# A change to a kernel

A Trainium2 kernel in Tile. Each change is traced through the code before it is run; then its result is given, and at the end why.

## The inputs

From the reference program:

~~~python
D_MODEL = 1024
BATCH = 1
SEQ = 512
DEPTH = 2
PLE_DIM = 256
N_MIXERS = 2
N_FOX_LAYERS = (DEPTH + 1) // 2
N_DIL_LAYERS = DEPTH // 2
FOX_HEADS = 16
FOX_HEAD_DIM = D_MODEL // FOX_HEADS
FOX_WIDTH = FOX_HEADS * FOX_HEAD_DIM
FOX_IN = 4 * FOX_WIDTH + FOX_HEADS
QUERY_BLOCK = 128
FORGET_BIAS_CENTER = 2.0
DIL_PATTERN = ((128, 1), (512, 4), (2048, 16))
DIL_GROUPS = len(DIL_PATTERN)
DIL_HEADS_PER_GROUP = 8
DIL_HEAD_DIM = D_MODEL // DIL_HEADS_PER_GROUP
DIL_HEADS = DIL_GROUPS * DIL_HEADS_PER_GROUP
DIL_QKV = DIL_HEADS * DIL_HEAD_DIM
DIL_WIDTH = DIL_HEADS_PER_GROUP * DIL_HEAD_DIM
DIL_IN = 3 * DIL_QKV + DIL_WIDTH
ALIBI_MAX_EXP = 8.0
RMS_EPS = 1e-6
kernel_name = "fox_dilated_hybrid_trunk"
_drawn_inputs = setup_inputs
def setup_inputs(seed: int = 0) -> dict:
    key = jax.random.key(seed)
    ks = jax.random.split(key, 14)
    f32 = jnp.float32
    nrm = lambda k, shape, fan_in: jax.random.normal(k, shape, f32) * fan_in ** -0.5
    return {
        "x": jax.random.normal(ks[0], (BATCH, SEQ, D_MODEL), f32),
        "p": jax.random.normal(ks[1], (DEPTH, BATCH, SEQ, PLE_DIM), f32),
        "fox_norm": 1.0 + 0.02 * jax.random.normal(ks[2], (N_FOX_LAYERS, D_MODEL), f32),
        "fox_w_in": nrm(ks[3], (N_FOX_LAYERS, D_MODEL, FOX_IN), D_MODEL),
        "fox_b_f": FORGET_BIAS_CENTER + 0.5 * jax.random.normal(ks[4], (N_FOX_LAYERS, FOX_HEADS), f32),
        "fox_w_out": nrm(ks[5], (N_FOX_LAYERS, FOX_WIDTH, D_MODEL), FOX_WIDTH),
        "dil_norm": 1.0 + 0.02 * jax.random.normal(ks[6], (N_DIL_LAYERS, D_MODEL), f32),
        "dil_w_in": nrm(ks[7], (N_DIL_LAYERS, D_MODEL, DIL_IN), D_MODEL),
        "dil_w_out": nrm(ks[8], (N_DIL_LAYERS, DIL_WIDTH, D_MODEL), DIL_WIDTH),
        "ple_w_up": nrm(ks[9], (DEPTH, PLE_DIM, D_MODEL), PLE_DIM),
        "ple_w_gate": nrm(ks[10], (DEPTH, D_MODEL, D_MODEL), D_MODEL),
        "final_norm": 1.0 + 0.02 * jax.random.normal(ks[11], (D_MODEL,), f32),
    }
def setup_inputs(seed=0):
    import zlib
    import numpy as np
    out = dict(_drawn_inputs(seed))
    spreads = {}
    factors = {'fox_norm': 7.237, 'dil_norm': 8.0, 'final_norm': 2.831}
    for name, (base, spread) in spreads.items():
        noise = np.random.default_rng([zlib.crc32(name.encode()), seed]).standard_normal(out[name].shape)
        drawn = base * np.exp(spread * noise) if base else spread * noise
        out[name] = __import__('jax').numpy.asarray(drawn.astype(out[name].dtype))
    for name, factor in factors.items():
        out[name] = (out[name] * factor).astype(out[name].dtype)
    return out
~~~

## The kernel

This version passes the check below. Parts that the changes do not touch are left out, as marked.

~~~python
from collections import deque
from contextlib import ExitStack
import concourse.bass as bass
import concourse.tile as tile
from concourse import mybir
from concourse._compat import with_exitstack
F32 = mybir.dt.float32
F32R = mybir.dt.float32r
I32 = mybir.dt.int32
AF = mybir.ActivationFunctionType
OP = mybir.AluOpType
PS = bass.MemoryType.PSUM
P, T, D, KT, NB = 128, 512, 1024, 8, 4
# ... lines 14 to 16 left out
def f32(ap):
    return ap.bitcast(F32)
@with_exitstack
def trunk_kernel(ctx, tc, x, p, fox_norm, fox_w_in, fox_b_f, fox_w_out, dil_norm, dil_w_in,
                 dil_w_out, ple_w_up, ple_w_gate, final_norm, out):
    nc = tc.nc
    PE, ACT, DVE, POOL, SP = nc.tensor, nc.scalar, nc.vector, nc.gpsimd, nc.sync
# ... lines 24 to 30 stand in the diff
        return f"{s}_{uid[0]}"
# ... lines 32 to 38 stand in the diff
        def add(self, w, k0, nk, c0, cw, pad=0):
            self.items.append((w, k0, nk, c0, cw, pad))
            return len(self.items) - 1
        def _load(self, i):
            w, k0, nk, c0, cw, pad = self.items[i]
            t = base.tile([P, nk, pad or cw], F32, tag="wraw", bufs=self.RAW, name=nm("wraw"))
            if pad:
                POOL.memset(t, 0.0)
            src = w[k0 * P:(k0 + nk) * P, c0:c0 + cw].rearrange("(k p) c -> p k c", p=P)
            SP.dma_start(t[:, :, :cw], src)
            self.raw[i] = t
        def _split(self, i):
            t = self.raw.pop(i)
            hi = base.tile(list(t.shape), F32R, tag="whi", bufs=self.SPLIT, name=nm("whi"))
            lo = base.tile(list(t.shape), F32R, tag="wlo", bufs=self.SPLIT, name=nm("wlo"))
            ACT.activation(hi, t, AF.Copy)
            DVE.tensor_tensor(lo, t, f32(hi), OP.subtract)
            self.parts[i] = (hi, lo)
        def prefetch(self, n):
            while self.nd < min(n, len(self.items)):
                self._load(self.nd)
                self.nd += 1
        def get(self, i):
            assert i == self.nu, (i, self.nu)
            self.nu += 1
            e = i + 1 + self.EARLY
            while self.ns < min(e, len(self.items)):
                self.prefetch(self.ns + 1)
                self._split(self.ns)
                self.ns += 1
            self.prefetch(i + 1 + self.AHEAD)
            return self.parts.pop(i)
    ws = Stream()
    fw, dw = fox_w_in[0], dil_w_in[0]
    def tok_granules(w, c0, nk=KT):
# ... lines 74 to 79 stand in the diff
    g_q, g_k, g_z = [], [], []
    for i in range(8):
        g_q.append(feat_granule(fw, i * P))
# ... lines 83 to 89 stand in the diff
    for hf in range(2):
        for g in range(3):
            g_dv[hf, g] = tok_granules(dw, 6144 + g * 1024 + hf * 512)
        for j in range(4 * hf, 4 * hf + 4):
            for g in range(3):
                g_dq[j, g] = feat_granule(dw, g * 1024 + j * P)
                g_dk[j, g] = feat_granule(dw, 3072 + g * 1024 + j * P)
            g_dz[j] = feat_granule(dw, 9216 + j * P)
    g_do = [tok_granules(dil_w_out[0], c * 512) for c in range(2)]
    g_g1 = [tok_granules(ple_w_gate[1], c * 512) for c in range(2)]
    class Side:
        def __init__(self):
            self.q, self.t, self.gens = deque(), 0, deque()
        def push(self, fn, lag=0):
            self.q.append((self.t + lag, fn))
        def tick(self, n=1.0):
            self.t += 1
            while self.q and self.q[0][0] <= self.t:
                self.q.popleft()[1]()
        def flush(self):
# ... lines 110 to 146 stand in the diff
        return a[:, k, :].rearrange("p (i r) -> p i r", r=4)[:, :, r]
    flip = [0]
    def feature_rows(act, granule, evac):
        wh, wl = ws.get(granule)
        t = bank(flip[0])
        flip[0] ^= 1
        for k in range(KT):
            xh, xl = act[0][:, k, :], act[1][:, k, :]
            PE.matmul(t, wh[:, k, :], xh, start=(k == 0), stop=False)
            PE.matmul(t, wh[:, k, :], xl, start=False, stop=False)
            PE.matmul(t, wl[:, k, :], xh, start=False, stop=(k == KT - 1))
            if k % 2 == 1:
                if k == KT - 1:
                    evac(t)
                yield
    def split_out(hi, lo, src):
# ... lines 163 to 170 stand in the diff
                           pattern=[[-1, P]], channel_multiplier=1)
    def act_pair(name):
        hi = base.tile([P, KT, T], F32R, tag="acthi", bufs=2, name=nm(name))
        lo = base.tile([P, KT, T], F32R, tag="actlo", bufs=2, name=nm(name))
        return hi, lo
    tb = [0]
    def transpose_to(act, k0, b, src):
        t = bank(4 + tb[0])
        tb[0] ^= 1
        for i in range(4):
            PE.transpose(t[:, i * P:(i + 1) * P], src[:, i * P:(i + 1) * P], ident)
        tv = t.rearrange("p (k n) -> p k n", k=4)
        split_out(act[0][:, k0:k0 + 4, b * P:(b + 1) * P],
                  act[1][:, k0:k0 + 4, b * P:(b + 1) * P], tv)
    def load_gain(g, pool, name):
        t = pool.tile([P, D], F32, tag="gain", bufs=1, name=nm(name))
        ACT.dma_start(t, bass.AP(tensor=g.tensor, offset=g.offset, ap=[[0, P], [1, D]]))
        return t
    def rstd_of(pool, ss):
# ... lines 190 to 195 stand in the diff
        for _ in range(3):
            DVE.scalar_tensor_tensor(t, y, xh, y, OP.mult, OP.mult)
            DVE.scalar_tensor_tensor(y, t, 1.5, y, OP.add, OP.mult)
# ... lines 199 to 218 stand in the diff
            for c in range(2):
                square_sum(sp, xs[b][:, c * 512:(c + 1) * 512], ss[:, c:c + 1])
            rstd = rstd_of(sp, ss)
# ... lines 222 to 242 stand in the diff
    POOL.affine_select(out=wide[:, 384:512], in_=wide[:, 384:512], compare_op=OP.is_ge, fill=BIG,
                       base=0, pattern=[[-1, P]], channel_multiplier=1)
    q1, q2, k1, k2 = ([fp.tile([P, T], F32R, name=f"{n}{s}") for s in "ab"]
                      for n in ("q1", "q2", "k1", "k2"))
    for s in range(2):
        o = 64 * (1 - s)
        DVE.memset(f32(q2[s])[o:o + 64], 0.0)
# ... lines 250 to 260 stand in the diff
    def f_evac(t):
        with tc.tile_pool(name="gate", bufs=1) as gp:
            u, e, w, l = (gp.tile([16, T], F32, name=nm("f")) for _ in range(4))
            ACT.activation(u, t[:16], AF.Identity, bias=bf)
            DVE.scalar_tensor_tensor(e, u, -1.0, u, OP.mult, OP.max)
            ACT.activation(e, e, AF.Exp, scale=-1.0)
            DVE.tensor_scalar(w, e, 1.0, None, OP.add)
            ACT.activation(l, w, AF.Ln)
            DVE.scalar_tensor_tensor(e, w, 1.0, e, OP.subtract, OP.subtract)
            ACT.activation(w, l, AF.Exp, scale=-1.0)
            DVE.tensor_tensor(e, e, w, OP.mult)
            DVE.tensor_tensor(l, l, e, OP.subtract)
            DVE.scalar_tensor_tensor(l, u, 0.0, l, OP.min, OP.subtract)
            DVE.tensor_tensor_scan(u, l, l, 0.0, OP.add, OP.bypass)
            ACT.activation(cc[:16], u, AF.Copy)
            DVE.tensor_tensor(cc[64:80], u, f32(cc[:16]), OP.subtract)
            ACT.preload_act_table_set("exp_and_others")
    drive(feature_rows(xnT, g_f, f_evac))
    drive(token_rows(xnT, range(4), g_v[1], blk, v_evac(1)))
    def q_evac(t):
        for s in range(2):
            a, o = 64 * s, 64 * (1 - s)
# ... lines 283 to 308 stand in the diff
            st["p"].append(pt)
            off = 0
            for b in range(NB):
                n = (b + 1) * P
                t = bank(2 + b % 2)
                nn = max(n, 256)
                PE.matmul(t[:, :nn], q1[s][:, b * P:(b + 1) * P], k1[s][:, :nn], start=True, stop=False)
                PE.matmul(t[:, :nn], q2[s][:, b * P:(b + 1) * P], k2[s][:, :nn], start=False, stop=True)
                DVE.tensor_tensor_reduce(out=pt[:, off:off + n], in0=t[:, :n], in1=wide[:, 512 - n:],
                                         scale=1.0, scalar=3e38, op0=OP.add, op1=OP.min,
# ... lines 319 to 333 stand in the diff
        for s in range(2):
            pt = st["p"][s]
            for grp in ((0,), (1,), (2, 3)):
                t = bank(4 + tb[0])
                tb[0] ^= 1
                n = 0
                for kb in grp:
                    for qb in range(kb, NB):
                        o = qb * (qb + 1) // 2 * P + kb * P
# ... lines 343 to 353 stand in the diff
                q0 = min(kb, 2) * P
# ... lines 355 to 470 stand in the diff
    POOL.affine_select(out=m0, in_=m0, compare_op=OP.is_ge, fill=BIG, base=P, pattern=[[-1, 256]],
                       channel_multiplier=1)
    POOL.affine_select(out=m0, in_=m0, compare_op=OP.is_ge, fill=BIG, base=0, pattern=[[1, 256]],
                       channel_multiplier=-1)
    POOL.iota(d1, pattern=[[-4, P]], base=0, channel_multiplier=4, allow_small_or_imprecise_dtypes=True)
    POOL.memset(m1, 0.0)
    POOL.affine_select(out=m1, in_=m1, compare_op=OP.is_ge, fill=BIG, base=0, pattern=[[-1, P]],
                       channel_multiplier=1)
    POOL.memset(m2, BIG)
    for n in range(32):
        POOL.affine_select(out=m2, in_=m2, compare_op=OP.not_equal, fill=0.0, base=-4 * n,
                           pattern=[[-1, P]], channel_multiplier=1)
    slope = lambda g, j: 2.0 ** (-8.0 * (g * 8 + j + 1) / 24)
    scale = 128 ** -0.5
    ozT2 = act_pair("ozT2")
    st_dram = {}
    def dil_scores(j, st):
        bias0 = dp.tile([P, 256], F32, tag="bias0", bufs=1, name=nm("bias0"))
        bias1 = dp.tile([P, 256], F32, tag="bias1", bufs=1, name=nm("bias1"))
        DVE.scalar_tensor_tensor(bias0, d0, slope(0, j), m0, OP.mult, OP.add)
        DVE.scalar_tensor_tensor(bias1[:, :P], d1, slope(1, j), m1, OP.mult, OP.add)
# ... lines 492 to 499 stand in the diff
            t = bank(2 + h)
            for b in (2 * h, 2 * h + 1):
                c0 = P if b == 0 else 0
                o = (b % 2) * 256
                PE.matmul(t[:, o + c0:o + 256], q[0][:, b * P:(b + 1) * P],
                          k[0][:, max(b - 1, 0) * P:(b + 1) * P], start=True, stop=True)
            for b in (2 * h, 2 * h + 1):
                c0 = P if b == 0 else 0
# ... lines 508 to 516 stand in the diff
            for r in (2 * h, 2 * h + 1):
                for g in (1, 2):
                    o = (r % 2) * 256 + (g - 1) * P
                    PE.matmul(t[:, o:o + P], q[g][:, r, :], k[g][:, r, :], start=True, stop=True)
            for r in (2 * h, 2 * h + 1):
# ... lines 522 to 551 stand in the diff
        for b in range(NB):
            c0 = P if b == 0 else 0
            DVE.tensor_scalar(p0[:, b, c0:], p0[:, b, c0:], w[:, 0, b:b + 1], None, OP.mult)
        for r in range(NB):
            DVE.tensor_scalar(p1[:, r, :], p1[:, r, :], w[:, 0, 4 + r:5 + r], None, OP.mult)
        yield
        yield
        pt0 = dp.tile([P, 8, P], F32, tag="pt0", bufs=1, name=nm("pt0"))
        pt1 = dp.tile([P, 8, P], F32, tag="pt1", bufs=1, name=nm("pt1"))
        for pp, pt, lo in ((p0, pt0, 1), (p1, pt1, 0)):
            for h in range(2):
                t = bank(4 + tb[0])
                tb[0] ^= 1
                first = lo if h == 0 else 0
                for n in range(first, 4):
                    m = 4 * h + n
                    PE.transpose(t[:, n * P:(n + 1) * P], pp[:, m // 2, (m % 2) * P:(m % 2 + 1) * P], ident)
                src = t[:, first * P:].rearrange("p (n q) -> p n q", q=P)
# ... lines 570 to 573 left out
                yield
        o0, o1 = bank(6), bank(7)
        for b in range(NB):
            cs = slice(b * P, (b + 1) * P)
            if b > 0:
                PE.matmul(o0[:, cs], v[0][:, b - 1, jc:jc + P], pt0[:, 2 * b, :], start=True, stop=False)
            PE.matmul(o0[:, cs], v[0][:, b, jc:jc + P], pt0[:, 2 * b + 1, :], start=(b == 0), stop=True)
        yield
        for r in range(NB):
            cs = slice(r * P, (r + 1) * P)
            for g in (1, 2):
                PE.matmul(o1[:, cs], v[g][:, r, jc:jc + P], pt1[:, 2 * r + g - 1, :],
                          start=(g == 1), stop=(g == 2))
        u = dp.tile([P, T], F32, tag="u", bufs=2, name=nm("u"))
        ACT.activation(u.rearrange("p (i r) -> p r i", r=4), o1.rearrange("p (r i) -> p r i", r=4), AF.Copy)
        DVE.tensor_tensor(u, o0, u, OP.add)
# ... lines 590 to 597 stand in the diff
        for g in range(3):
            def dv_evac(b, t, g=g, v=v):
                if b % 2:
# ... lines 601 to 610 stand in the diff
                for nme, gr, sc in (("q", g_dq, -scale), ("k", g_dk, 1.0)):
                    shape = [P, T] if g == 0 else [P, 4, P]
                    d = dp.tile(shape, F32, tag=f"{nme}{g}", bufs=1, name=nm(nme))
                    st[nme].append(d)
# ... lines 615 to 638 stand in the diff
def kernel(**inputs):
    import numpy as _np
    import concourse.bacc as _bacc
    import concourse.tile as _tile
    from concourse import mybir as _mybir
    from concourse.bass_utils import run_bass_kernel_spmd as _run
    nc = _bacc.Bacc("TRN2", target_bir_lowering=False, num_devices=1)
    arrays, args = {}, []
    for name in _INS:
        a = _np.ascontiguousarray(inputs[name])
        arrays[f"in_{name}_dram"] = a
        args.append(nc.dram_tensor(f"in_{name}_dram", a.shape, _mybir.dt.from_np(a.dtype), kind="ExternalInput").ap())
    for i, (shape, dtype) in enumerate(_OUTS):
        dt = _mybir.dt.from_np(_np.dtype(dtype))
        args.append(nc.dram_tensor(f"out_{i}_dram", shape, dt, kind="ExternalOutput").ap())
# ... lines 654 to 658 left out
~~~

## The check

Each version is built for the chip and then run in the instruction-level simulator with its race detector on. The run must end, and the outputs must be finite and agree with the reference within bounds. A version can fail by a data race, a semaphore race, a deadlock, NaN or inf, wrong values, a read of memory that it has not written, or a refusal by the build. The simulator fills memory that was never written with NaN and refuses most reads of bytes that still belong to an earlier tile. Tile gives a tile its slot at its first write; tiles of one tag take their slots in the order in which the code first writes them, while other ready work may be reordered; a deadlock over slots is found when the kernel is built. The race detector takes semaphore waits and drains, with what follows from them, as order. Queue order serves between TensorE's matmuls and transposes, except in the row-tile case below; on another engine it does not order a compute instruction's write after an earlier compute instruction's read, whatever the distance. It also counts as data races, when nothing orders them, two engines on one PSUM bank and 32-partition quadrant, reads included; two matmuls from different row tiles of one tiling mode into one bank and quadrant; and two Pool instructions in which different Q7 cores both read or both write the same 16 partitions, the cores being counted from each operand's start partition. A wait on an engine's compute instruction covers its earlier compute instructions. Most reads of SBUF or PSUM bytes last written under another tensor's name are refused, padding included.

## Change 1, to the kernel above

~~~diff
--- before.py
+++ after.py
@@ -24,7 +24,7 @@
     base = ctx.enter_context(tc.tile_pool(name="base", bufs=1))
     ps = ctx.enter_context(tc.tile_pool(name="ps", bufs=1, space=PS))
     dram = ctx.enter_context(tc.tile_pool(name="dram", bufs=1, space=bass.MemoryType.DRAM))
-    ctx.enter_context(tc.manual_schedule())
+    pass
     uid = [0]
     def nm(s):
         uid[0] += 1
@@ -32,7 +32,7 @@
     def bank(i):
         return ps.tile([P, 512], F32, tag=f"bank{i}", bufs=1, name=nm("ps"))
     class Stream:
-        RAW, SPLIT, AHEAD, EARLY = 3, 3, 3, 1
+        RAW, SPLIT, AHEAD, EARLY = 3, 5, 3, 1
         def __init__(self):
             self.items, self.raw, self.parts = [], {}, {}
             self.nd = self.ns = self.nu = 0
@@ -74,6 +74,7 @@
         return [ws.add(w, k, 2, c0, 512) for k in range(0, nk, 2)]
     def feat_granule(w, c0):
         return ws.add(w, 0, KT, c0, P)
+    g_up0 = [ws.add(ple_w_up[0], 0, 2, c * 512, 512) for c in range(2)]
     g_v = [tok_granules(fw, 2048)]
     g_f = ws.add(fw, 0, KT, 4096, 16, pad=P)
     g_v.append(tok_granules(fw, 2560))
@@ -83,7 +84,6 @@
         g_k.append(feat_granule(fw, 1024 + i * P))
         g_z.append(feat_granule(fw, 3072 + i * P))
     g_fo = [tok_granules(fox_w_out[0], c * 512) for c in range(2)]
-    g_up0 = [ws.add(ple_w_up[0], 0, 2, c * 512, 512) for c in range(2)]
     g_g0 = [tok_granules(ple_w_gate[0], c * 512) for c in range(2)]
     g_up1 = [ws.add(ple_w_up[1], 0, 2, c * 512, 512) for c in range(2)]
     g_dv, g_dq, g_dk, g_dz = {}, {}, {}, {}
@@ -110,37 +110,51 @@
             while self.q:
                 self.q.popleft()[1]()
     side = Side()
-    def drive(main, gen=None, rate=1.0):
-        acc = 0.0
-        for _ in main:
+    chain = deque()
+    def step(n=1):
+        for _ in range(n):
+            while chain:
+                try:
+                    next(chain[0])
+                    break
+                except StopIteration:
+                    chain.popleft()
+    def drive(main, steps=1):
+        for i, _ in enumerate(main):
             side.tick()
-            if gen is not None:
-                acc += rate
-                while acc >= 1.0:
-                    acc -= 1.0
-                    next(gen, None)
-    def finish(gen):
-        for _ in gen:
-            pass
-    def token_rows(act, banks, granules, lhs, evac, group=1, nk=KT):
+            step(steps if isinstance(steps, int) else steps[i])
+    def finish():
+        while chain:
+            step()
+    def token_rows(act, banks, granules, lhs, evac, group=1, nk=KT, halves=False):
         tiles = [None] * NB
         ng = len(granules)
         for g0 in range(0, ng, group):
-            parts = [(gi, *ws.get(granules[gi])) for gi in range(g0, g0 + group)]
+            parts = {}
             for b in range(NB):
                 if tiles[b] is None:
                     tiles[b] = bank(banks[b])
-                for gi, wh, wl in parts:
-                    for kk in range(2):
-                        k = 2 * gi + kk
-                        xh, xl = lhs(act[0], k, b), lhs(act[1], k, b)
-                        first, last = k == 0, k == nk - 1
-                        PE.matmul(tiles[b], xh, wh[:, kk, :], start=first, stop=False)
-                        PE.matmul(tiles[b], xh, wl[:, kk, :], start=False, stop=False)
-                        PE.matmul(tiles[b], xl, wh[:, kk, :], start=False, stop=last)
-                if g0 + group == ng:
-                    evac(b, tiles[b])
-                yield
+                end = g0 + group >= ng
+                cols = ((0, 256), (256, 512)) if halves and b == NB - 1 and end else ((0, 512),)
+                for c0, c1 in cols:
+                    for gi in range(g0, min(g0 + group, ng)):
+                        if gi not in parts:
+                            parts[gi] = ws.get(granules[gi])
+                        wh, wl = parts[gi]
+                        o = tiles[b][:, c0:c1]
+                        for kk in range(2):
+                            k = 2 * gi + kk
+                            xh, xl = lhs(act[0], k, b), lhs(act[1], k, b)
+                            first, last = k == 0, k == nk - 1
+                            PE.matmul(o, xh, wh[:, kk, c0:c1], start=first, stop=False)
+                            PE.matmul(o, xh, wl[:, kk, c0:c1], start=False, stop=False)
+                            PE.matmul(o, xl, wh[:, kk, c0:c1], start=False, stop=last)
+                        if gi == ng - 1:
+                            if len(cols) > 1:
+                                evac(b, o, c0, c1)
+                            else:
+                                evac(b, o)
+                        yield
     def blk(a, k, b):
         return a[:, k, b * P:(b + 1) * P]
     def residue(a, k, r):
@@ -163,8 +177,6 @@
         ACT.activation(hi, src, AF.Copy)
         DVE.tensor_tensor(lo, src, f32(hi), OP.subtract)
     ident = base.tile([P, P], F32, name="ident")
-    dist = base.tile([P, 256], F32, name="dist")
-    tmp0 = base.tile([P, 256], F32, name="tmp0")
     def consts():
         POOL.memset(ident, 0.0)
         POOL.affine_select(out=ident, in_=ident, compare_op=OP.not_equal, fill=1.0, base=0,
@@ -190,6 +202,8 @@
         w = pool.tile([P, 4], F32, tag="rstd", bufs=4, name=nm("rstd"))
         ms, xh, y, t = (w[:, i:i + 1] for i in range(4))
         DVE.tensor_tensor(ms, ss[:, 0:1], ss[:, 1:2], OP.add)
+        for i in range(2, ss.shape[1]):
+            DVE.tensor_tensor(ms, ms, ss[:, i:i + 1], OP.add)
         DVE.tensor_scalar(ms, ms, 1.0 / D, EPS, OP.mult, OP.add)
         DVE.tensor_scalar(xh, ms, -0.5, None, OP.mult)
         DVE.tensor_scalar(y.bitcast(I32), ms.bitcast(I32), -0.5, 1597463007.0, OP.mult, OP.add)
@@ -199,20 +213,44 @@
         return y
     def square_sum(pool, src, acc):
         j = pool.tile([P, 512], F32, tag="junk", bufs=1, name=nm("junk"))
-        ACT.activation(j, src, AF.Square, accum_out=acc)
+        ACT.activation(j[:, :src.shape[1]], src, AF.Square, accum_out=acc)
     fox = ExitStack()
     vp = fox.enter_context(tc.tile_pool(name="foxv", bufs=1))
     xnT = act_pair("xnT")
+    up_dram = [[dram.tile([P, D], F32, name=f"up{l}_dram{b}") for b in range(NB)] for l in range(2)]
+    h_dram = [dram.tile([P, D], F32, name=f"h_dram{b}") for b in range(NB)]
+    def load_p(L, pool):
+        pin = pool.tile([P, NB, 256], F32, tag="pin", bufs=1, name=nm("pin"))
+        for b in range(NB):
+            SP.dma_start(pin[:, b, :], p[L, 0, b * P:(b + 1) * P, :])
+        return pin
+    def up_rows(L, pool, pin, granules):
+        pT = [pool.tile([P, 2, T], F32R, tag=f"pT{i}", bufs=1, name=nm("pT")) for i in range(2)]
+        for k in range(2):
+            t = bank(4 + tb[0])
+            tb[0] ^= 1
+            for b in range(NB):
+                PE.transpose(t[:, b * P:(b + 1) * P], pin[:, b, k * P:(k + 1) * P], ident)
+            split_out(pT[0][:, k, :], pT[1][:, k, :], t)
+        for c in range(2):
+            def evac(b, t):
+                u = pool.tile([P, 512], F32, tag="upo", bufs=3, name=nm("upo"))
+                ACT.activation(u, t, AF.Copy, scale=0.5)
+                SP.dma_start(up_dram[L][b][:, c * 512:(c + 1) * 512], u)
+            yield from token_rows(pT, range(4), [granules[c]], blk, evac, nk=2)
     with tc.tile_pool(name="start", bufs=1) as sp:
-        xs = []
-        for b in range(NB):
-            t = sp.tile([P, D], F32, tag="x", bufs=4, name=nm("x"))
-            ACT.dma_start(t, x[0, b * P:(b + 1) * P, :])
-            xs.append(t)
-            if b == 0:
-                gain = load_gain(fox_norm, sp, "gain")
-                ws.prefetch(2)
         consts()
+        pin = load_p(0, sp)
+        ws.prefetch(1)
+        xs = [sp.tile([P, D], F32, tag="x", bufs=4, name=nm("x")) for _ in range(NB)]
+        def load_x(b):
+            SP.dma_start(xs[b], x[0, b * P:(b + 1) * P, :])
+        load_x(0)
+        ws.prefetch(2)
+        load_x(1)
+        gain = load_gain(fox_norm, sp, "gain")
+        load_x(2)
+        load_x(3)
         ACT.preload_act_table_set("natural_log_exp_and_others")
         def start_block(b):
             ss = sp.tile([P, 2], F32, tag="ss", bufs=2, name=nm("ss"))
@@ -222,21 +260,22 @@
             xn = sp.tile([P, D], F32, tag="xn", bufs=2, name=nm("xn"))
             DVE.scalar_tensor_tensor(xn, xs[b], rstd, gain, OP.mult, OP.mult)
             for c in range(2):
-                transpose_to(xnT, 4 * c, b, xn[:, c * 512:(c + 1) * 512])
-        start_block(0)
+                side.push(lambda c=c: transpose_to(xnT, 4 * c, b, xn[:, c * 512:(c + 1) * 512]), 1)
         v_hi = vp.tile([P, NB, D], F32R, name="v_hi")
         v_lo = vp.tile([P, NB, D], F32R, name="v_lo")
         def v_evac(c):
             def f(b, t):
                 split_out(v_hi[:, b, c * 512:(c + 1) * 512], v_lo[:, b, c * 512:(c + 1) * 512], t)
             return f
-        n = 0
-        for _ in token_rows(xnT, range(4), g_v[0], blk, v_evac(0), group=2):
-            n += 1
-            if n < NB:
-                start_block(n)
-            else:
-                side.tick()
+        for n, _ in enumerate(up_rows(0, sp, pin, g_up0)):
+            side.tick()
+            if n in (4, 7):
+                start_block((n - 4) // 3)
+        side.flush()
+        for n, _ in enumerate(token_rows(xnT, range(4), g_v[0], blk, v_evac(0), group=4)):
+            side.tick()
+            if n in (1, 4):
+                start_block(2 + (n - 1) // 3)
     fp = fox.enter_context(tc.tile_pool(name="fox", bufs=1))
     wide = fp.tile([P, 512], F32, name="wide")
     DVE.memset(wide, 0.0)
@@ -250,11 +289,9 @@
         DVE.memset(f32(q2[s])[o:o + 2], 1.0)
         DVE.memset(f32(k2[s])[o:o + 64], 0.0)
     PTN = 1408
-    pth = [fp.tile([P, PTN], F32R, name=f"pth{s}") for s in range(2)]
-    ptl = [fp.tile([P, PTN], F32R, name=f"ptl{s}") for s in range(2)]
-    for s in range(2):
-        DVE.memset(f32(pth[s])[:, 1152:1280], 0.0)
-        DVE.memset(f32(ptl[s])[:, 1152:1280], 0.0)
+    pth, ptl = (fp.tile([P, PTN], F32R, name=n) for n in ("pth", "ptl"))
+    DVE.memset(f32(pth)[:, 1152:1280], 0.0)
+    DVE.memset(f32(ptl)[:, 1152:1280], 0.0)
     bf = fp.tile([16, 1], F32, name="bf")
     ACT.dma_start(bf, fox_b_f.rearrange("o h -> h o"))
     cc = fp.tile([P, T], F32R, name="cc")
@@ -283,26 +320,29 @@
             ACT.activation(q1[s][a:a + 64], t[a:a + 64], AF.Copy, scale=-0.125)
             DVE.scalar_tensor_tensor(q1[s][o:o + 64], t[a:a + 64], -0.125, f32(q1[s])[a:a + 64],
                                      OP.mult, OP.subtract)
-            DVE.tensor_copy(q2[s][a:a + 64], f32(q1[s])[a:a + 64])
-    def k_evac(i):
+            ACT.activation(q2[s][a:a + 64], t[a:a + 64], AF.Copy, scale=-0.125)
+    def c_rows(i):
+        for s in range(2):
+            o = 64 * (1 - s)
+            POOL.dma_start(k2[s][o:o + 2], cc.rearrange("(s p) n -> s p n", s=2)[:, 2 * i + s, :])
+    def k_evac(t):
+        for s in range(2):
+            a, o = 64 * s, 64 * (1 - s)
+            ACT.activation(k1[s][a:a + 64], t[a:a + 64], AF.Copy)
+            DVE.tensor_tensor(k2[s][a:a + 64], t[a:a + 64], f32(k1[s])[a:a + 64], OP.subtract)
+            ACT.activation(k1[s][o:o + 64], t[a:a + 64], AF.Copy)
+    def silu2_evac(dst):
         def f(t):
-            for s in range(2):
-                a, o = 64 * s, 64 * (1 - s)
-                POOL.dma_start(k2[s][o:o + 2],
-                               cc.rearrange("(s p) n -> s p n", s=2)[:, 2 * i + s, :])
-                ACT.activation(k1[s][a:a + 64], t[a:a + 64], AF.Copy)
-                DVE.tensor_tensor(k2[s][a:a + 64], t[a:a + 64], f32(k1[s])[a:a + 64], OP.subtract)
-                DVE.tensor_copy(k1[s][o:o + 64], f32(k1[s])[a:a + 64])
-        return f
-    def silu2_evac(pool, dst):
-        def f(t):
-            th = pool.tile([P, T], F32, tag="th", bufs=1, name=nm("th"))
-            ACT.activation(th, t, AF.Tanh, scale=0.5)
-            DVE.scalar_tensor_tensor(dst, th, 1.0, t, OP.add, OP.mult)
+            ACT.activation(dst, t, AF.Tanh, scale=0.5)
+            DVE.scalar_tensor_tensor(dst, dst, 1.0, t, OP.add, OP.mult)
         return f
     ozT = act_pair("ozT")
     def fox_scores(st):
-        st["p"], st["l"] = [], []
+        st["p"] = []
+        late = deque()
+        def normalize(w, b, pr):
+            DVE.reciprocal(w[:, 8 + b:9 + b], w[:, 4 + b:5 + b])
+            DVE.tensor_scalar(pr, pr, w[:, 8 + b:9 + b], None, OP.mult)
         for s in range(2):
             pt = fp.tile([P, 1280], F32, tag="prob", bufs=2, name=nm("prob"))
             w = fp.tile([P, 12], F32, tag="fstat", bufs=4, name=nm("fstat"))
@@ -319,15 +359,14 @@
                                          accum_out=w[:, b:b + 1])
                 ACT.activation(pt[:, off:off + n], pt[:, off:off + n], AF.Exp, scale=-1.0,
                                bias=w[:, b:b + 1], accum_out=w[:, 4 + b:5 + b])
+                while len(late) > 1:
+                    late.popleft()()
+                late.append(lambda w=w, b=b, pr=pt[:, off:off + n]: normalize(w, b, pr))
                 off += n
                 if b > 0:
                     yield
-            DVE.reciprocal(w[:, 8:12], w[:, 4:8])
-            off = 0
-            for b in range(NB):
-                n = (b + 1) * P
-                DVE.tensor_scalar(pt[:, off:off + n], pt[:, off:off + n], w[:, 8 + b:9 + b], None, OP.mult)
-                off += n
+        while late:
+            late.popleft()()
     PTO = (0, 512, 896, 1152)
     def fox_values(i, st, sz):
         oz = fp.tile([P, T], F32, tag="oz", bufs=1, name=nm("oz"))
@@ -343,11 +382,11 @@
                         PE.transpose(t[:, n:n + P], pt[:, o:o + P], ident)
                         n += P
                 if grp == (2, 3):
-                    split_out(pth[s][:, 896:1152], ptl[s][:, 896:1152], t[:, :256])
-                    split_out(pth[s][:, 1280:1408], ptl[s][:, 1280:1408], t[:, 256:384])
+                    split_out(pth[:, 896:1152], ptl[:, 896:1152], t[:, :256])
+                    split_out(pth[:, 1280:1408], ptl[:, 1280:1408], t[:, 256:384])
                 else:
                     o = PTO[grp[0]]
-                    split_out(pth[s][:, o:o + n], ptl[s][:, o:o + n], t[:, :n])
+                    split_out(pth[:, o:o + n], ptl[:, o:o + n], t[:, :n])
                 yield
             ot = bank(6 + s)
             for kb in range(NB):
@@ -355,116 +394,85 @@
                 n = T - q0
                 o = PTO[kb]
                 vh, vl = (v[:, kb, i * P:(i + 1) * P] for v in (v_hi, v_lo))
-                PE.matmul(ot[:, q0:], vh, pth[s][:, o:o + n], start=(kb == 0), stop=False)
-                PE.matmul(ot[:, q0:], vh, ptl[s][:, o:o + n], start=False, stop=False)
-                PE.matmul(ot[:, q0:], vl, pth[s][:, o:o + n], start=False, stop=(kb == NB - 1))
+                PE.matmul(ot[:, q0:], vh, pth[:, o:o + n], start=(kb == 0), stop=False)
+                PE.matmul(ot[:, q0:], vh, ptl[:, o:o + n], start=False, stop=False)
+                PE.matmul(ot[:, q0:], vl, pth[:, o:o + n], start=False, stop=(kb == NB - 1))
             a = 64 * s
             DVE.scalar_tensor_tensor(oz[a:a + 64], ot[a:a + 64], 0.5, sz[a:a + 64], OP.mult, OP.mult)
+            if s == 1:
+                split_out(ozT[0][:, i, :], ozT[1][:, i, :], oz)
             yield
-        split_out(ozT[0][:, i, :], ozT[1][:, i, :], oz)
-        yield
-    tail = None
+    c_rows(0)
     for i in range(8):
-        drive(feature_rows(xnT, g_q[i], q_evac), tail)
-        drive(feature_rows(xnT, g_k[i], k_evac(i)), tail, 1.25)
-        if tail is not None:
-            finish(tail)
+        drive(feature_rows(xnT, g_q[i], q_evac), (2, 1, 1, 1))
+        if i > 0:
+            c_rows(i)
+        drive(feature_rows(xnT, g_k[i], k_evac), 1)
         st = {}
-        sc = fox_scores(st)
         sz = fp.tile([P, T], F32, tag="sz", bufs=2, name=nm("sz"))
-        drive(feature_rows(xnT, g_z[i], silu2_evac(fp, sz)), sc, 1.5)
-        finish(sc)
-        tail = fox_values(i, st, sz)
-    def mid_layer(L, act, g_out, g_up, g_gate, resid, prev_tail, prev_stack, nxt, g_next=None,
-                  up_from=None):
-        st = {"open": True}
+        chain.extend((fox_scores(st), fox_values(i, st, sz)))
+        drive(feature_rows(xnT, g_z[i], silu2_evac(sz)), (1 if i else 0, 1, 2, 1))
+    def mid_layer(L, act, g_out, g_gate, resid, prev, g_next, done, halves=False):
         env = {}
         def open_mid():
-            prev_stack.close()
-            mp = env["pool"] = ctx_mid.enter_context(tc.tile_pool(name=f"mid{L}", bufs=1))
+            finish()
+            prev.close()
+            mp = env["pool"] = mid.enter_context(tc.tile_pool(name=f"mid{L}", bufs=1))
             env["h"] = mp.tile([P, NB, D], F32, name=nm("h"))
             env["up"] = mp.tile([P, NB, D], F32, name=nm("up"))
-            env["xr"] = []
             for b in range(NB):
-                t = mp.tile([P, D], F32, tag="xr", bufs=4, name=nm("xr"))
-                SP.dma_start(t, resid(b))
-                env["xr"].append(t)
+                SP.dma_start(env["h"][:, b, :], resid(b))
+            for b in range(NB):
+                SP.dma_start(env["up"][:, b, :], up_dram[L][b])
             env["hT"] = act_pair("hT")
-            if up_from is not None:
-                for b in range(NB):
-                    SP.dma_start(env["up"][:, b, :], up_from[b])
+            env["gain"] = load_gain(g_next, mp, "gain")
+            env["ss"] = mp.tile([P, NB, 3], F32, name=nm("ss"))
         def out_evac(c):
             def f(b, t):
-                if "pool" not in env:
-                    finish(prev_tail)
+                if not env:
                     open_mid()
-                s = slice(c * 512, (c + 1) * 512)
-                DVE.tensor_tensor(env["h"][:, b, s], t, env["xr"][b][:, s], OP.add)
-                side.push(lambda: transpose_to(env["hT"], 4 * c, b, env["h"][:, b, s]), 2)
+                h = env["h"][:, b, c * 512:(c + 1) * 512]
+                DVE.tensor_tensor(h, t, h, OP.add)
+                side.push(lambda: transpose_to(env["hT"], 4 * c, b, h), 2)
             return f
-        drive(token_rows(act, range(4), g_out[0], blk, out_evac(0)), prev_tail, 1.25)
+        drive(token_rows(act, range(4), g_out[0], blk, out_evac(0)))
         drive(token_rows(act, range(4), g_out[1], blk, out_evac(1)))
-        mp, h, up, hT = env["pool"], env["h"], env["up"], env["hT"]
-        if g_up is not None:
-            drive(up_rows(L, mp, g_up, up, None))
-        gain = load_gain(g_next, mp, "gain")
-        ss = mp.tile([P, NB, 2], F32, name=nm("ss"))
+        mp, h, up, hT, ss = (env[n] for n in ("pool", "h", "up", "hT", "ss"))
         def gate_evac(c):
-            def f(b, t):
-                s = slice(c * 512, (c + 1) * 512)
-                th = mp.tile([P, 512], F32, tag="th", bufs=2, name=nm("th"))
+            def f(b, t, c0=0, c1=512):
+                s = slice(c * 512 + c0, c * 512 + c1)
+                th = mp.tile([P, 512], F32, tag="th", bufs=3, name=nm("th"))[:, :c1 - c0]
                 ACT.activation(th, t, AF.Tanh, scale=0.5)
                 DVE.scalar_tensor_tensor(th, th, 1.0, up[:, b, s], OP.add, OP.mult)
                 DVE.tensor_tensor(h[:, b, s], h[:, b, s], th, OP.add)
-                square_sum(mp, h[:, b, s], ss[:, b, c:c + 1])
-                if c == 1:
-                    nxt(b, mp, h, ss[:, b, :], gain)
+                n = c + (c0 > 0)
+                square_sum(mp, h[:, b, s], ss[:, b, n:n + 1])
+                if halves and b == NB - 1:
+                    DVE.tensor_tensor(h[:, b, s], h[:, b, s], env["gain"][:, s], OP.mult)
+                if s.stop == D:
+                    done(b, mp, h, ss[:, b, :n + 1], env["gain"])
             return f
         drive(token_rows(hT, range(4), g_gate[0], blk, gate_evac(0)))
-        drive(token_rows(hT, range(4), g_gate[1], blk, gate_evac(1)))
-    def up_rows(L, pool, granules, dst, spill):
-        pT = [pool.tile([P, 2, T], F32R, tag=f"pT{i}", bufs=1, name=nm("pT")) for i in range(2)]
-        pin = pool.tile([P, NB, 256], F32, tag="pin", bufs=1, name=nm("pin"))
-        SP.dma_start(pin, p[L, 0].rearrange("(b p) c -> p b c", p=P))
-        for k in range(2):
-            t = bank(4 + tb[0])
-            tb[0] ^= 1
-            for b in range(NB):
-                PE.transpose(t[:, b * P:(b + 1) * P], pin[:, b, k * P:(k + 1) * P], ident)
-            split_out(pT[0][:, k, :], pT[1][:, k, :], t)
+        drive(token_rows(hT, range(4), g_gate[1], blk, gate_evac(1), group=4, halves=halves))
+        return mp
+    xn2T = []
+    def to_dil(b, mp, h, ss, gain):
+        if b == 0:
+            xn2T.append(act_pair("xn2T"))
+        SP.dma_start(h_dram[b], h[:, b, :])
+        rstd = rstd_of(mp, ss)
+        xn = mp.tile([P, D], F32, tag="xn", bufs=2, name=nm("xn"))
+        DVE.scalar_tensor_tensor(xn, h[:, b, :], rstd, gain, OP.mult, OP.mult)
         for c in range(2):
-            def evac(b, t):
-                s = slice(c * 512, (c + 1) * 512)
-                ACT.activation(dst[:, b, s], t, AF.Copy, scale=0.5)
-                if spill is not None and c == 1:
-                    SP.dma_start(spill[b], dst[:, b, :])
-            yield from token_rows(pT, (0, 1, 2, 3), [granules[c]], blk, evac, nk=2)
-    h_dram = [dram.tile([P, D], F32, name=f"h_dram{b}") for b in range(NB)]
-    up_dram = [dram.tile([P, D], F32, name=f"up_dram{b}") for b in range(NB)]
-    ctx_mid = ExitStack()
-    xn2 = {}
-    def to_dil(b, mp, h, ss, gain):
-        def f():
-            if b == 0:
-                xn2["T"] = act_pair("xn2T")
-            rstd = rstd_of(mp, ss)
-            xn = mp.tile([P, D], F32, tag="xn", bufs=2, name=nm("xn"))
-            DVE.scalar_tensor_tensor(xn, h[:, b, :], rstd, gain, OP.mult, OP.mult)
-            SP.dma_start(h_dram[b], h[:, b, :])
-            xn2[b] = xn
-            for c in range(2):
-                side.push(lambda c=c: transpose_to(xn2["T"], 4 * c, b, xn[:, c * 512:(c + 1) * 512]), 2)
-        side.push(f, 1)
-        xn2["pool"], xn2["h"] = mp, h
-    mid_layer(0, ozT, g_fo, g_up0, g_g0, lambda b: x[0, b * P:(b + 1) * P, :], tail, fox,
-              to_dil, g_next=dil_norm)
-    up1 = xn2["pool"].tile([P, NB, D], F32, tag="up1", bufs=1, name="up1")
-    drive(up_rows(1, xn2["pool"], g_up1, up1, up_dram))
+            side.push(lambda c=c: transpose_to(xn2T[0], 4 * c, b, xn[:, c * 512:(c + 1) * 512]), 3)
+    mid = ExitStack()
+    mp = mid_layer(0, ozT, g_fo, g_g0, lambda b: x[0, b * P:(b + 1) * P, :], fox, dil_norm, to_dil)
+    drive(up_rows(1, mp, load_p(1, mp), g_up1))
     side.flush()
-    ctx_mid.close()
+    mid.close()
     dil = ExitStack()
     dp = dil.enter_context(tc.tile_pool(name="dil", bufs=1))
-    xT = xn2["T"]
+    xT = xn2T[0]
     d0, m0, d1, m1, m2 = (dp.tile([P, n], F32, name=f"dm{i}") for i, n in enumerate((256, 256, P, P, P)))
     POOL.iota(d0, pattern=[[-1, 256]], base=P, channel_multiplier=1, allow_small_or_imprecise_dtypes=True)
     POOL.memset(m0, 0.0)
@@ -492,8 +500,8 @@
         DVE.scalar_tensor_tensor(bias1[:, P:], d1, slope(2, j), m2, OP.mult, OP.add)
         p0 = dp.tile([P, NB, 256], F32, tag="p0", bufs=2, name=nm("p0"))
         p1 = dp.tile([P, NB, 256], F32, tag="p1", bufs=2, name=nm("p1"))
-        own = dp.tile([P, 2, 8], F32, tag="own", bufs=2, name=nm("own"))
-        oth = dp.tile([P, 2, 8], F32, tag="oth", bufs=2, name=nm("oth"))
+        own = dp.tile([P, 8, 2], F32, tag="own", bufs=2, name=nm("own"))
+        oth = dp.tile([P, 8, 2], F32, tag="oth", bufs=2, name=nm("oth"))
         st.update(p0=p0, p1=p1, own=own, oth=oth)
         q, k = st["q"], st["k"]
         for h in range(2):
@@ -508,9 +516,9 @@
                 o = (b % 2) * 256
                 DVE.tensor_tensor_reduce(out=p0[:, b, c0:], in0=t[:, o + c0:o + 256], in1=bias0[:, c0:],
                                          scale=1.0, scalar=3e38, op0=OP.add, op1=OP.min,
-                                         accum_out=own[:, 0, b:b + 1])
+                                         accum_out=own[:, b, 0:1])
                 ACT.activation(p0[:, b, c0:], p0[:, b, c0:], AF.Exp, scale=-1.0,
-                               bias=own[:, 0, b:b + 1], accum_out=own[:, 1, b:b + 1])
+                               bias=own[:, b, 0:1], accum_out=own[:, b, 1:2])
             yield
         for h in range(2):
             t = bank(2 + h)
@@ -522,30 +530,28 @@
                 o = (r % 2) * 256
                 DVE.tensor_tensor_reduce(out=p1[:, r, :], in0=t[:, o:o + 256], in1=bias1,
                                          scale=1.0, scalar=3e38, op0=OP.add, op1=OP.min,
-                                         accum_out=own[:, 0, 4 + r:5 + r])
+                                         accum_out=own[:, 4 + r, 0:1])
                 ACT.activation(p1[:, r, :], p1[:, r, :], AF.Exp, scale=-1.0,
-                               bias=own[:, 0, 4 + r:5 + r], accum_out=own[:, 1, 4 + r:5 + r])
+                               bias=own[:, 4 + r, 0:1], accum_out=own[:, 4 + r, 1:2])
             yield
-        da = dram.tile([2, T], F32, tag="sta", bufs=2, name=nm("sta"))
-        db = dram.tile([2, T], F32, tag="stb", bufs=2, name=nm("stb"))
-        for s in range(2):
-            POOL.dma_start(da[s].rearrange("(b p) -> p b", p=P), own[:, s, 0:4])
-            POOL.dma_start(db[s].rearrange("(i r) -> i r", r=4), own[:, s, 4:8])
-        for s in range(2):
-            POOL.dma_start(oth[:, s, 0:4], db[s].rearrange("(b p) -> p b", p=P))
-            POOL.dma_start(oth[:, s, 4:8], da[s].rearrange("(i r) -> i r", r=4))
+        da = dram.tile([T, 2], F32, tag="sta", bufs=2, name=nm("sta"))
+        db = dram.tile([T, 2], F32, tag="stb", bufs=2, name=nm("stb"))
+        SP.dma_start(da.rearrange("(b p) s -> p b s", p=P), own[:, 0:4, :])
+        SP.dma_start(db.rearrange("(i r) s -> i r s", r=4), own[:, 4:8, :])
+        POOL.dma_start(oth[:, 4:8, :], da.rearrange("(i r) s -> i r s", r=4))
+        POOL.dma_start(oth[:, 0:4, :], db.rearrange("(b p) s -> p b s", p=P))
     def dil_values(j, st, sz):
-        for _ in range(6):
+        for _ in range(4):
             yield
         own, oth, p0, p1, v = st["own"], st["oth"], st["p0"], st["p1"], st["v"]
         jc = (j % 4) * P
         w = dp.tile([P, 4, 8], F32, tag="alpha", bufs=2, name=nm("alpha"))
-        DVE.tensor_tensor(w[:, 2, :], own[:, 0, :], oth[:, 0, :], OP.min)
-        DVE.tensor_tensor(w[:, 0, :], w[:, 2, :], own[:, 0, :], OP.subtract)
-        DVE.tensor_tensor(w[:, 1, :], w[:, 2, :], oth[:, 0, :], OP.subtract)
+        DVE.tensor_tensor(w[:, 2, :], own[:, :, 0], oth[:, :, 0], OP.min)
+        DVE.tensor_tensor(w[:, 0, :], w[:, 2, :], own[:, :, 0], OP.subtract)
+        DVE.tensor_tensor(w[:, 1, :], w[:, 2, :], oth[:, :, 0], OP.subtract)
         ACT.activation(w[:, 0:2, :], w[:, 0:2, :], AF.Exp)
-        DVE.tensor_tensor(w[:, 2, :], w[:, 0, :], own[:, 1, :], OP.mult)
-        DVE.tensor_tensor(w[:, 3, :], w[:, 1, :], oth[:, 1, :], OP.mult)
+        DVE.tensor_tensor(w[:, 2, :], w[:, 0, :], own[:, :, 1], OP.mult)
+        DVE.tensor_tensor(w[:, 3, :], w[:, 1, :], oth[:, :, 1], OP.mult)
         DVE.tensor_tensor(w[:, 2, :], w[:, 2, :], w[:, 3, :], OP.add)
         DVE.reciprocal(w[:, 3, :], w[:, 2, :])
         DVE.tensor_tensor(w[:, 0, :], w[:, 0, :], w[:, 3, :], OP.mult)
@@ -590,8 +596,6 @@
         DVE.scalar_tensor_tensor(u, u, 0.5, sz, OP.mult, OP.mult)
         split_out(ozT2[0][:, j, :], ozT2[1][:, j, :], u)
         yield
-    tail = None
-    v = None
     for hf in range(2):
         v = [dp.tile([P, NB, 512], F32, tag=f"v{g}", bufs=(2 if g == 0 else 1), name=nm("v"))
              for g in range(3)]
@@ -601,10 +605,7 @@
                     ACT.activation(v[g][:, b, :], t, AF.Copy)
                 else:
                     DVE.tensor_copy(v[g][:, b, :], t)
-            drive(token_rows(xT, range(4), g_dv[hf, g], blk if g == 0 else residue, dv_evac), tail)
-            if tail is not None and g == 0:
-                finish(tail)
-                tail = None
+            drive(token_rows(xT, range(4), g_dv[hf, g], blk if g == 0 else residue, dv_evac))
         for j in range(4 * hf, 4 * hf + 4):
             st = {"q": [], "k": [], "v": v}
             for g in range(3):
@@ -615,24 +616,27 @@
                     def qk_evac(t, d=d, g=g, sc=sc):
                         src = t if g == 0 else t.rearrange("p (i r) -> p r i", r=4)
                         ACT.activation(d, src, AF.Copy, scale=sc)
-                    drive(feature_rows(xT, gr[j, g], qk_evac), tail)
-            if tail is not None:
-                finish(tail)
+                    drive(feature_rows(xT, gr[j, g], qk_evac))
+            finish()
             sz = dp.tile([P, T], F32, tag="sz", bufs=2, name=nm("sz"))
-            sc_gen = dil_scores(j, st)
-            drive(feature_rows(xT, g_dz[j], silu2_evac(dp, sz)), sc_gen)
-            finish(sc_gen)
-            tail = dil_values(j, st, sz)
+            chain.extend((dil_scores(j, st), dil_values(j, st, sz)))
+            drive(feature_rows(xT, g_dz[j], silu2_evac(sz)), (0, 1, 1, 1))
     def to_out(b, mp, h, ss, gain):
         rstd = rstd_of(mp, ss)
         o = mp.tile([P, D], F32, tag="o", bufs=2, name=nm("o"))
-        DVE.scalar_tensor_tensor(o, h[:, b, :], rstd, gain, OP.mult, OP.mult)
-        SP.dma_start(out[0, b * P:(b + 1) * P, :], o)
-    ctx_mid = ExitStack()
-    mid_layer(1, ozT2, g_do, None, g_g1, lambda b: h_dram[b], tail, dil, to_out,
-              g_next=final_norm, up_from=up_dram)
+        dst = out[0, b * P:(b + 1) * P, :]
+        if b == NB - 1:
+            DVE.tensor_scalar(o[:, :512], h[:, b, :512], rstd, None, OP.mult)
+            ACT.activation(o[:, 512:], h[:, b, 512:], AF.Copy, scale=rstd)
+            SP.dma_start(dst[:, :512], o[:, :512])
+            ACT.dma_start(dst[:, 512:], o[:, 512:])
+        else:
+            DVE.scalar_tensor_tensor(o, h[:, b, :], rstd, gain, OP.mult, OP.mult)
+            SP.dma_start(dst, o)
+    mid = ExitStack()
+    mid_layer(1, ozT2, g_do, g_g1, lambda b: h_dram[b], dil, final_norm, to_out, halves=True)
     side.flush()
-    ctx_mid.close()
+    mid.close()
 _INS = ['x', 'p', 'fox_norm', 'fox_w_in', 'fox_b_f', 'fox_w_out', 'dil_norm', 'dil_w_in', 'dil_w_out',
         'ple_w_up', 'ple_w_gate', 'final_norm']
 _OUTS = [((1, 512, 1024), 'float32')]
~~~

### Trace

1. The hunks in order.
- Manual scheduling goes; `SPLIT` 3→5.
- `g_up0` moves to the front of the stream.
- `drive`/`finish` now use a global `chain` and `step`; `token_rows` fetches lazily and gains `halves`.
- `dist` and `tmp0` go; `rstd_of` takes 3 columns; `square_sum` takes narrow sources.
- The start section computes up-projection 0 first and spills it to `up_dram`.
- `pth`/`ptl` become one tile each; `q_evac`, `k_evac`, `silu2_evac` and `c_rows` are reworked.
- Fox normalization is deferred; the `ozT` split moves under `s == 1`.
- `mid_layer` adds the residual in place in `h`; `to_dil` becomes immediate.
- `own`/`oth` become [P, 8, 2], with four statistics DMAs.
- The `dil_values` waits go 6→4; the dilated z drives use `(0, 1, 1, 1)`; `to_out` splits the last block.

2. Stream order. Calls to `get` must satisfy `i == self.nu`. The granules are up0 (0, 1), v0 (2..5), f (6), v1 (7..10), then q/k/z per i, fo, g0, up1, the dilated set, do, g1. The calls come in that order. With `group=4`, `get` of the fourth part also splits one more, so 5 `whi` are live against `SPLIT` = 5. The sixth back is the previous granule, whose matmuls are all emitted. Closed.

3. Space, fox phase, in bytes.
- Base: wraw 12288, whi 20480, wlo 20480, acts 65536, ident 512, in all 119296.
- Fox: v 32768, wide 2048, q/k 16384, pth/ptl 11264, cc 2048, gate 8192, prob 10240, oz 2048, sz 4096, about 300 small, near 89400.
- The total is near 208700. The Trainium skill's SBUF page gives about 208 KiB usable, 212992 bytes. It fits.

4. Start section. Is `xnT` written before it is read? `up_rows` yields 8 times; n = 4 and n = 7 run `start_block(0)` and `(1)`; block 0's transposes come at tick n = 5, and `side.flush()` emits block 1's. In v0, n = 1 and n = 4 start blocks 2 and 3, with transposes at ticks n = 2 and n = 5. Block 2's matmuls follow n = 7 and block 3's follow n = 11. Written first.

5. Fox interleave. `fox_scores` yields 6 times and `fox_values` 8.
- i = 0: z gives 0+1+2+1 = 4 steps, so scores has 2 yields left.
- i = 1: q's first 2 steps finish the score yields, before `q_evac` overwrites `q1`. The other 3 q steps bring values to 3, k to 7. z: step 1 gives values 8, the other 4 give scores 1..4. This state repeats through i = 7.
- The deferred normalizations run out at the resume that ends scores, before values transposes `pt`. In order.

6. Fox into `g_fo`. Left over: 2 score yields and 8 value yields. The first steps emit scores b = 2 (bank 2) and b = 3 (bank 3), before `token_rows` opens its own bank 2 and bank 3. `ozT[:, 7]` is split before values yield 8, at step 10. The granule holding k = 6, 7 (gi = 3) begins after 12 steps. Written first, with two steps spare.

7. Shared `pth`: s = 1 overwrites after s = 0's matmuls in program order, and dependencies are tracked per tile. Columns 1152:1280 stay zero. No fault.

8. `mid_layer` and halves. For b = 3, c = 1: c0 = 0 gives n = 1 and stop 768; c0 = 256 gives n = 2 and stop 1024, so `done` gets `ss[:, 3, :3]`, all three columns written. The second half's start matmul clears the bank's bits after the first half's sums are complete, so per the Trainium skill's PSUM page the data survives. `h` is multiplied by gain after the square sum, and `to_out` then applies only rstd for b = 3. Consistent.

9. Statistics layout. `da` holds group 0 by token and `db` groups 1 and 2; the reads map i*4+r and b*128+p as before. SP writes and Pool reads meet in the tracked DRAM tile. Fine.

10. Dilated interleave. `dil_scores` yields 4 times. z gives 0+1+1+1 = 3, so one score yield remains when the drive ends. For the next j, step 1 emits it, before the first `qk_evac` (after three steps) rewrites `q0`. At hf = 1 the first step emits its bank 3 use before b = 3 opens bank 3. `v1` is rewritten in the g = 1 drive, after 16 steps, when 13 suffice. No slot cycle.

11. Dilated into `g_do`: is `ozT2[:, 7]` written before k = 7 is read? The yields of `dil_values`: `range(4)` gives 4; the bare pair 5, 6; the transposes, one per `h`, 7..10; after the `o0` loop, 11; after `split_out(ozT2[0][:, j, :], ...)`, 12. Unseen lines could add yields there, not remove these.
After j = 7's z drive the chain holds 1 score yield and 12 value yields. `finish()` stands before `chain.extend`, so it does not drain them. `drive(token_rows(act, ...))` has one step per yield. Step 1 is score yield 4. Step 2 meets StopIteration, issues the statistics DMAs and reaches values yield 1. Step m reaches values yield m−1, so step 12 reaches 11: `o0` is emitted, while `o1`, `u` and the split are not.

12. `token_rows` with `group=1` yields four times per granule, so after 12 yields it resumes at gi = 3, b = 0, with kk = 1, k = 7. It emits `PE.matmul(o, xh, wh...)` with `xh = ozT2[0][:, 7, 0:128]`, and the same of `ozT2[1]`. Does `open_mid` drain the chain first? `finish()` is reached through `evac(b, o)`, called after both kk trips, so the matmuls precede the write in program order. Dependency tracking sees no earlier writer of that region; the write becomes a later one. The region lies in an `acthi` slot: xnT, ozT, hT, xn2T, ozT2 is the tag's order over 2 slots, so it holds layer 0's `hT` bytes.

13. The interleave was tested at every handover. Fox clears with two steps to spare; the dilated handover needs 13 steps and has 12. The early read is fixed by emission order on every schedule: k = 7, b = 0 of `ozT2` is read with bytes last written under `hT`. The simulator should refuse that read before any wrong value is compared. No earlier fault was found.

Verdict before the run: it reads memory that it has not written, or goes out of bounds (chance of passing: 6 in 100).

### Result

The version read memory that it had not written, or went out of bounds.

~~~text
RuntimeError: Attempt to read data for sbuf tensor ozT2_521_3556 (id: 326) accessed memory that's potentially conflicting with
  - hT_400_2767 (line 185, id: 238)
~~~

## Trying a fix

Steps 11 and 12 found this: ozT2_521_3556 is the `ozT2` tile, and hT_400_2767 the previous tenant of its slot. The last head's split must be emitted one step earlier. A fourth step in the z drive supplies it by finishing all score yields before the handover.

~~~diff
--- before.py
+++ after.py
@@ -621,5 +621,5 @@
             sz = dp.tile([P, T], F32, tag="sz", bufs=2, name=nm("sz"))
             chain.extend((dil_scores(j, st), dil_values(j, st, sz)))
-            drive(feature_rows(xT, g_dz[j], silu2_evac(sz)), (0, 1, 1, 1))
+            drive(feature_rows(xT, g_dz[j], silu2_evac(sz)), (1, 1, 1, 1))
     def to_out(b, mp, h, ss, gain):
         rstd = rstd_of(mp, ss)
~~~

Four z steps emit all four score yields, so the twelfth step of the `g_do` drive reaches values yield 12, after `split_out`, and the k = 7 matmuls follow. The margin is zero steps but emission order is fixed. Scores use banks 2 and 3, z uses bank 0 or 1, values still start after `sz` is written, and no tile is added. A race or value fault hidden behind the refusal, in `halves` or `to_out`, is the remaining risk. Chance of passing: 84 in 100.

The patched version passed the check.

The run confirms that the early read is gone and that nothing else failed the check; the patched version was not run on a chip. The patch cures the fault. The fourth step applies to all eight heads, so the delay before each head's first scores is given up. The zero margin rests on left-out lines 570 to 573 holding no yield, which the pass bears out. A drain before granule 3 in `mid_layer` would be another place to mend.

## Why change 1 failed

The rule comes from the code and the message: Tile orders conflicting accesses by program order, so a write emitted after the read cannot feed it. The old kernel had finished the scores with `finish(sc_gen)` and made 15 tail steps (12 × 1.25) against 14 yields before granule 3.

On a chip (not run) block 0 would multiply stale values: wrong output.

The trace in hindsight. Steps 11 and 12 decided it. Step 12's slot order is borne out by the message. Step 11 touched the four left-out lines in the transpose loop, but rightly noted that they could only add yields. The patched version keeps the fox interleave, the `group=4` fetch, the shared `pth` and the statistics layout, so the doubts closed in steps 2 to 9 did not fail that check. In the patched version the dilated interleave of step 10 runs with the fourth z step.

To carry over. Where a generator writes a tile that a later loop reads, and a change alters how many steps it is given, count its yields, leftovers of earlier generators included, against the steps made before the first read of the last slice. A drain placed in that loop's evacuation comes after the read.
